# A change to a kernel

A Trainium2 kernel in raw Bass. Each change is traced through the code before it is run; then its result is given, and at the end why.

## The inputs

From the reference program:

~~~python
D_MODEL = 1024
BATCH = 1
SEQ = 1024
DEPTH = 1
HEAD_DIM = 64
DSA_HEADS = 8
IDX_HEADS = 8
IDX_DIM = 64
TOPK_MAX = 256
SWA_HEADS = 8
SWA_KV_HEADS = 2
WINDOW = 128
BLOCK = 128
MEM_TOKENS = 256
MEM_HEADS = 4
MEM_HEAD_DIM = D_MODEL // MEM_HEADS
D_MIX = (DSA_HEADS + SWA_HEADS) * HEAD_DIM
D_FF = 4 * D_MODEL
ROPE_THETA = 10000.0
LN_EPS = 1e-5
DEEPNORM_ALPHA = (2.0 * DEPTH) ** 0.25
DEEPNORM_BETA = (8.0 * DEPTH) ** -0.25
IN_SIZES = (DSA_HEADS * HEAD_DIM, HEAD_DIM, HEAD_DIM,
            IDX_HEADS * IDX_DIM, IDX_DIM, IDX_HEADS,
            SWA_HEADS * HEAD_DIM, SWA_KV_HEADS * HEAD_DIM, SWA_KV_HEADS * HEAD_DIM)
IN_COLS = sum(IN_SIZES)
kernel_name = "hymba_dsa_swa_sink_deepnorm_layer"
_drawn_inputs = setup_inputs
def setup_inputs(seed: int = 0) -> dict:
    key = jax.random.key(seed)
    ks = jax.random.split(key, 20)
    f32 = jnp.float32
    n = lambda k, shape, s: jax.random.normal(k, shape, f32) * s
    x = n(ks[0], (BATCH, SEQ, D_MODEL), 1.0)
    mem = n(ks[1], (BATCH, MEM_TOKENS, D_MODEL), 1.0)
    positions = jnp.broadcast_to(jnp.arange(SEQ, dtype=jnp.int32)[None, :], (BATCH, SEQ))
    return {
        "x": x,
        "mem": mem,
        "positions": positions,
        "w_in": n(ks[2], (DEPTH, D_MODEL, IN_COLS), D_MODEL ** -0.5),
        "b_in": n(ks[3], (DEPTH, IN_COLS), 0.01),
        "swa_sinks": n(ks[4], (DEPTH, SWA_HEADS), 0.5),
        "w_o": n(ks[5], (DEPTH, D_MIX, D_MODEL), D_MIX ** -0.5 * DEEPNORM_BETA),
        "ln1_g": 1.0 + n(ks[6], (DEPTH, D_MODEL), 0.02),
        "ln1_b": n(ks[7], (DEPTH, D_MODEL), 0.02),
        "wq_mem": n(ks[8], (DEPTH, D_MODEL, D_MODEL), D_MODEL ** -0.5),
        "wk_mem": n(ks[9], (DEPTH, D_MODEL, D_MODEL), D_MODEL ** -0.5),
        "wv_mem": n(ks[10], (DEPTH, D_MODEL, D_MODEL), D_MODEL ** -0.5),
        "wo_mem": n(ks[11], (DEPTH, D_MODEL, D_MODEL), D_MODEL ** -0.5 * DEEPNORM_BETA),
        "ln2_g": 1.0 + n(ks[12], (DEPTH, D_MODEL), 0.02),
        "ln2_b": n(ks[13], (DEPTH, D_MODEL), 0.02),
        "w_up": n(ks[14], (DEPTH, D_MODEL, D_FF), D_MODEL ** -0.5 * DEEPNORM_BETA),
        "w_down": n(ks[15], (DEPTH, D_FF, D_MODEL), D_FF ** -0.5 * DEEPNORM_BETA),
        "ln3_g": 1.0 + n(ks[16], (DEPTH, D_MODEL), 0.02),
        "ln3_b": n(ks[17], (DEPTH, D_MODEL), 0.02),
    }
def setup_inputs(seed=0):
    import zlib
    import numpy as np
    out = dict(_drawn_inputs(seed))
    spreads = {}
    factors = {'b_in': 8.0,
     'swa_sinks': 8.0,
     'ln1_g': 2.723,
     'ln1_b': 2.851,
     'ln2_g': 7.972,
     'ln2_b': 7.419,
     'ln3_g': 8.168,
     'ln3_b': 8.213}
    for name, (base, spread) in spreads.items():
        noise = np.random.default_rng([zlib.crc32(name.encode()), seed]).standard_normal(out[name].shape)
        drawn = base * np.exp(spread * noise) if base else spread * noise
        out[name] = __import__('jax').numpy.asarray(drawn.astype(out[name].dtype))
    for name, factor in factors.items():
        out[name] = (out[name] * factor).astype(out[name].dtype)
    return out
~~~

## The kernel

This version passes the check below. Parts that the changes do not touch are left out, as marked.

~~~python
import numpy as np
import concourse.bass as bass
from concourse import mybir
from concourse.alu_op_type import AluOpType as ALU
from contextlib import ExitStack
F32 = mybir.dt.float32
F32R = mybir.dt.float32r
I32 = mybir.dt.int32
U8 = mybir.dt.uint8
U16 = mybir.dt.uint16
BF16 = mybir.dt.bfloat16
ACT = mybir.ActivationFunctionType
AX = mybir.AxisListType
P = 128
SEQ = 1024
D = 1024
FF = 4096
HEAD = 64
HEADS = 8
MEM = 256
MEM_HEADS = 4
MEM_HEAD = D // MEM_HEADS
TOPK = 256
NT = SEQ // P
NK = D // P
HALF = 512
ALPHA = 2.0 ** 0.25
# ... lines 28 to 32 left out
FIRST_TOPK_TILE = TOPK // P
V_COLS = HEADS + HEAD + 2 * HEAD
CHUNK = 2048
PIECES = 4
C_V, C_K, C_IQ, C_SQ, C_DQ = 0, 1, 2, 4, 6
C_MEM = 8
C_MIX = C_MEM + 4 * MEM_HEADS
C_G = C_MIX + 4
# ... lines 41 to 47 stand in the diff
TWO_PI = 2.0 * np.pi
PI_A = 6.28125
PI_B = float(np.float32(np.round((TWO_PI - PI_A) * 2 ** 20) / 2 ** 20))
PI_C = float(np.float32(TWO_PI - PI_A - PI_B))
ROUND = 1.5 * 2.0 ** 23
PI_DOWN = float(np.nextafter(np.float32(np.pi), np.float32(0)))
def rope_units():
    units = [(C_K, ("k", 0), hf) for hf in range(2)]
    units += [(C_IQ + m, ("iq", m), hf) for hf in range(2) for m in range(2)]
    for chunk, what in ((C_SQ, "sq"), (C_DQ, "dq")):
        for m in range(2):
            units += [(chunk + m, (what, m), hf) for hf in range(2)]
    return units
ROPE = rope_units()
# ... lines 62 to 90 left out
NS = len(BAND_HEADS)
PAIRS = HEADS // PAIR
DSA = [(i, h) for i in range(FIRST_TOPK_TILE, NT) for h in range(HEADS)]
ND = len(DSA)
BAND = 2 * P
# ... lines 96 to 103 left out
A_ATT = A_MEM + 10 * MEM_HEADS
A_UP = A_ATT + NT - FIRST_TOPK_TILE
L_ATT = 0
L_GEMM = L_ATT + ND
L_DOWN = L_GEMM + 3 * 2 * NT
# ... lines 109 to 143 left out
def product_steps():
    cost = [48, 48] + 4 * [12] + 4 * [12]
    total, at, steps = MEM_HEADS * sum(cost), 0, {}
# ... lines 147 to 150 left out
    return steps
# ... lines 152 to 154 left out
def last_uses():
    last = {}
    for r, (c, _, _) in enumerate(ROPE):
        last[c] = ("A", A_ROPE + 2 * r + 1)
    for h in range(MEM_HEADS):
        for what, use in enumerate((0, 1, 5, 9)):
            last[C_MEM + 4 * h + what] = ("A", A_MEM + 10 * h + use)
    for n in range(12):
# ... lines 163 to 174 stand in the diff
def build_layer(nc, a):
    def place(name, shape, dtype, kb):
        return nc.alloc_sbuf_tensor_at(name, shape, dtype, offset=base + int(kb * 1024))
    base = (nc.sbuf_base + 63) // 64 * 64
    ctx = ExitStack()
    with ctx:
        def sem(name):
            return ctx.enter_context(nc.semaphore(name))
        def sems(name, n):
            return [sem(f"{name}{i}") for i in range(n)]
        raw = [place(f"raw{s}", [P, CHUNK], F32, 8 * s) for s in range(2)]
        w_at = [16, 32, 80, 96]
        w_hi = [place(f"w_hi{s}", [P, CHUNK], F32R, w_at[s]) for s in range(4)]
        w_lo = [place(f"w_lo{s}", [P, CHUNK], F32R, w_at[s] + 8) for s in range(4)]
        x_hi = place("x_hi", [P, NK, SEQ], F32R, 48)
        x_lo = place("x_lo", [P, NK, SEQ], F32R, 80)
        h_buf = place("h_buf", [P, NT, D], F32, 48)
# ... lines 192 to 202 left out
        score, at = {}, 160.0
# ... lines 204 to 212 left out
        act_hi = place("act_hi", [P, NT, NK, P], F32R, 112)
        act_lo = place("act_lo", [P, NT, NK, P], F32R, 144)
# ... lines 215 to 245 left out
        p_store = place("p_store", [P, NT, HALF], F32, 176.5)
        gamma = place("gamma", [P, D], F32, 192.5)
        beta = place("beta", [P, D], F32, 196.5)
        x_res = [place(f"x_res{s}", [P, HALF], F32, 200.5 + 2 * s) for s in range(2)]
# ... lines 250 to 255 stand in the diff
        causal = place("causal", [P, 2 * P], F32, 206.5)
        bias_qk = place("bias_qk", [P, 14], F32, 207.5)
        sinks = place("sinks", [P, HEADS], F32, 207.5625)
# ... lines 259 to 273 left out
        banks = ctx.enter_context(nc.psum_tensor("banks", [P, 8 * HALF], F32))
        ring_a = [banks[:, s * HALF:(s + 1) * HALF] for s in range(2)]
        ring_l = [banks[:, (1 + s) * 2 * HALF:(2 + s) * 2 * HALF] for s in range(2)]
# ... lines 277 to 280 left out
        l_full, l_free = sems("l_full", 2), sems("l_free", 2)
        t_full, t_free = sems("t_full", 2), sems("t_free", 2)
        a_full, a_free = sems("a_full", 2), sems("a_free", 2)
        def freed(eng, sem2, n):
            if n >= 2:
                eng.wait_ge(sem2[n % 2], n // 2)
        def filled(eng, sem2, n):
            eng.wait_ge(sem2[n % 2], n // 2 + 1)
        def emptied(eng, sem2, n):
            eng.wait_ge(sem2[n % 2], n // 2 + 1)
        def chunk_used(eng, c):
            if c == C_V:
                eng.wait_ge(v_full, NT)
# ... lines 294 to 299 stand in the diff
            eng.wait_ge(sem3[n % 3], n // 3 + 1)
        def attended(eng, tile):
            if tile < N_BAND:
                eng.wait_ge(swa_multiplied, PAIRS * (tile + 1))
            else:
                filled(eng, a_full, A_ATT + tile - N_BAND)
        def normalised(eng, tile):
            if tile < N_BAND:
                eng.wait_ge(swa_free, tile + 1)
            else:
                emptied(eng, a_free, A_ATT + tile - N_BAND)
        def multiplied(eng, d):
            if d % HEADS == HEADS - 1:
                attended(eng, N_BAND + d // HEADS)
            else:
                eng.wait_ge(pv_done, d // HEADS * (HEADS - 1) + d % HEADS + 1)
# ... lines 316 to 329 left out
        x_in = sems("x_in", NK)
# ... lines 331 to 334 left out
        raw_in = sems("raw_in", 2)
        w_rounded = sem("w_rounded")
        v_w_rounded = sem("v_w_rounded")
        v_w_ready = sem("v_w_ready")
        w_ready = sem("w_ready")
# ... lines 340 to 361 left out
        ln_done = sem("ln_done")
        mem_bias_done = sem("mem_bias_done")
        mem_prob_done = sem("mem_prob_done")
        sq_done = sem("sq_done")
# ... lines 366 to 371 stand in the diff
        CONSTS = [("ident", ident), ("swa_mask", swa_mask), ("causal", causal),
                  ("bias_qk", bias_qk)]
        N_CONSTS = len(CONSTS) + 2
        def roped_split(eng, r, h):
            if r < POOL_SPLIT:
                eng.wait_ge(q_split, 2 * r + h + 1)
            else:
                eng.wait_ge(q_split_late, 2 * (r - POOL_SPLIT) + h + 1)
        def v_piece(p):
# ... lines 381 to 386 stand in the diff
        def source_of(c):
            if c < C_MEM:
                return [a["w_v"], a["w_k"], a["w_iq"][0], a["w_iq"][1], a["w_sq"][0], a["w_sq"][1],
                        a["w_dq"][0], a["w_dq"][1]][c]
            if c < C_MIX:
                h, what = divmod(c - C_MEM, 4)
                return a[("wk_mem", "wv_mem", "wq_mem", "wo_mem")[what]][h]
            if c < C_G:
                return a["w_o"][c - C_MIX]
            if c < C_MLP:
# ... lines 397 to 404 stand in the diff
            def load_gb(n):
                sp.dma_start(gamma[:], a["gamma"][n].partition_broadcast(P)).then_inc(gb_in, 16)
                sp.dma_start(beta[:], a["beta"][n].partition_broadcast(P)).then_inc(gb_in, 16)
            def load_queries(j):
# ... lines 409 to 415 left out
                for s in range(2):
                    sp.wait_ge(qk_stored[s], 64 * (units // 2))
                if j >= 3:
# ... lines 419 to 421 left out
                    elif before < N_BAND:
                        sp.wait_ge(swa_scored, PAIRS * (before + 1))
# ... lines 424 to 442 left out
            sp.dma_start(raw[0][:, 0:columns_of(0)], source_of(0)).then_inc(raw_in[0], 16)
            for k in range(4):
                sp.dma_start(x_raw[k][:], a["x_t"][k]).then_inc(x_in[k], 16)
            sp.dma_start(pos_i[:], a["positions"].partition_broadcast(P)).then_inc(pos_in, 16)
            sp.dma_start(inv_freq[:], a["inv_freq"]).then_inc(pos_in, 16)
            for k in range(4, 6):
                sp.dma_start(x_raw[k][:], a["x_t"][k]).then_inc(x_in[k], 16)
            sp.dma_start(raw[1][:], source_of(1)).then_inc(raw_in[1], 16)
            for k in range(6, NK):
                sp.dma_start(x_raw[k][:], a["x_t"][k]).then_inc(x_in[k], 16)
            sp.dma_start(b_v[:], a["bias_v"].partition_broadcast(P)).then_inc(consts_in, 16)
            sp.dma_start(sinks[:], a["sinks"].partition_broadcast(P)).then_inc(consts_in, 16)
# ... lines 455 to 461 stand in the diff
                    load_key(1, index_keys_in)
                    for j in range(N_INDEX_FIRST):
                        load_queries(j)
# ... lines 465 to 470 left out
                if c == C_MEM:
                    indexed(sp, i_full, len(IDX) - 1)
                    sp.dma_start(mem_raw[:], a["mem_t"]).then_inc(mem_in, 16)
                    for j in range(3):
                        load_queries(NT - FIRST_TOPK_TILE + j)
                if c == C_MEM + 4:
                    sp.wait_ge(wide_counted, N_EARLY_COUNTS)
# ... lines 478 to 483 left out
                if c == C_MIX + 2:
                    chunk_used(sp, C_MIX - 1)
                    for s in range(2):
                        sp.wait_ge(stored[s], 16 * 4 * MEM_HEADS)
                    attended(sp, 2 * NT - 1)
                    load_gb(0)
# ... lines 490 to 498 stand in the diff
                    sp.wait_ge(w_ready, PIECES * (c - 2))
                dst = raw[c % 2][:, 0:columns_of(c)]
# ... lines 501 to 506 stand in the diff
            sp.wait_ge(out_done, 16 * NT)
        @block.gpsimd
        def _(pool):
            def split_roped(r):
                for h in range(2):
                    pool.wait_ge(q_rounded, 2 * r + h + 1)
# ... lines 513 to 519 stand in the diff
                pool.wait_ge(raw_in[c % 2], 16 * (c // 2 + 1))
                if 2 <= c < C_MIX + 2:
                    chunk_used(pool, c - 2)
                elif C_MIX + 2 <= c < C_MIX + 4:
# ... lines 524 to 538 stand in the diff
                for n, (lh, ll, rh, rl) in enumerate(parts):
                    pe.matmul(dst, lh, rh, start=(first and n == 0), stop=False)
                    pe.matmul(dst, lh, rl, start=False, stop=False)
                    last = pe.matmul(dst, ll, rh, start=False, stop=(final and n == len(parts) - 1))
                return last
            def parts_of(c, k):
                s, n = slot_of(c), columns_of(c)
                return [w[s][:, 0:n].rearrange("p (k n) -> p k n", k=k) for w in (w_hi, w_lo)]
            wh, wl = parts_of(C_V, NK)
            for k in range(NK):
# ... lines 549 to 551 left out
                for t in range(NT):
                    tok = slice(t * P, (t + 1) * P)
                    mm = exact(v_bank[t][:, 0:V_COLS], [(x_hi[:, k, tok], x_lo[:, k, tok], wh[:, k, :], wl[:, k, :])],
                               first=(k == 0), final=(k == NK - 1))
                    if k == NK - 1:
                        mm.then_inc(v_full, 1)
            def project(r, j):
                c, _, hf = ROPE[r]
# ... lines 560 to 562 left out
                pe.wait_ge(w_ready, PIECES * c)
                freed(pe, a_free, n)
                wh, wl = parts_of(c, NK)
                col = slice(j * P, (j + 1) * P)
                tok = slice(hf * HALF, (hf + 1) * HALF)
                for k in range(NK):
                    mm = exact(ring_a[n % 2][:], [(wh[:, k, col], wl[:, k, col], x_hi[:, k, tok], x_lo[:, k, tok])],
                               first=(k == 0), final=(k == NK - 1))
                    if k == NK - 1:
                        mm.then_inc(a_full[n % 2], 1)
# ... lines 573 to 580 left out
            def split_scores(dst, q, key, k0, width):
                for lo in range(0, width, HALF):
                    hi = min(lo + HALF, width)
                    pe.matmul(dst[:, lo:hi], q, key_hi[key][:, k0 + lo:k0 + hi], start=True, stop=False)
                    mm = pe.matmul(dst[:, lo:hi], q, key_lo[key][:, k0 + lo:k0 + hi], start=False, stop=True)
# ... lines 586 to 683 left out
            def turn_probs(d):
                nk = DSA[d][0] + 1
                pe.wait_ge(prob_done, NS + d + 1)
                for g in range((nk + 3) // 4):
                    m = T_DSA[d] + g
                    freed(pe, t_free, m)
                    for j in range(4 * g, min(4 * g + 4, nk)):
                        mm = pe.transpose(ring_t[m % 2][:, (j % 4) * P:(j % 4 + 1) * P],
                                          prob[d % 2][:, j * P:(j + 1) * P], ident[:])
                    mm.then_inc(t_full[m % 2], 1)
            def times_values(d):
# ... lines 695 to 700 left out
                for j in range(i + 1):
                    mm = pe.matmul(ring_a[m % 2][:, h * HEAD:(h + 1) * HEAD], prob_t[d % 2][:, j * P:(j + 1) * P],
                                   v_all[:, j, HEADS:HEADS + HEAD], start=(j == 0), stop=(j == i))
                mm.then_inc(a_full[m % 2] if h == HEADS - 1 else pv_done, 1)
            def turn_tile(n, block_of):
                for g in range(2):
                    freed(pe, t_free, n + g)
                    for j in range(4):
                        mm = pe.transpose(ring_t[(n + g) % 2][:, j * P:(j + 1) * P],
                                          block_of(4 * g + j), ident[:])
                    mm.then_inc(t_full[(n + g) % 2], 1)
# ... lines 712 to 715 left out
            def turn_result(stage, t):
                n = T_STAGE + 2 * (stage * NT + t)
                if stage == 1:
                    pe.wait_ge(mem_prob_done, NT + t + 1)
                    turn_tile(n, lambda k: p_store[:, t, k * P:(k + 1) * P] if k < 4
                              else p_work[t % 2][:, (k - 4) * P:(k - 3) * P])
                else:
                    pe.wait_ge(ln_done, (stage // 2) * NT + t + 1)
                    turn_tile(n, lambda k: h_buf[:, t, k * P:(k + 1) * P])
            def act_split(stage, t):
                n = T_O + 2 * t if stage == 0 else T_STAGE + 2 * ((stage - 1) * NT + t)
                emptied(pe, t_free, n)
                emptied(pe, t_free, n + 1)
            def product(g):
                stage, ch, t = g // (2 * NT), g // NT % 2, g % NT
                n = L_GEMM + g
                c = C_MIX + 4 * stage + 2 * ch
                pe.wait_ge(w_ready, PIECES * (c + 1))
                act_split(stage, t)
                freed(pe, l_free, n)
                for kh in range(2):
                    wh, wl = parts_of(c + kh, 4)
                    mm = exact(ring_l[n % 2][:, 0:HALF],
                               [(act_hi[:, t, 4 * kh + k, :], act_lo[:, t, 4 * kh + k, :],
# ... lines 740 to 791 stand in the diff
                    mm.then_inc(l_full[n % 2], 1)
            project_pairs(0, len(ROPE))
            for n in range(NS + ND + 3):
                if n < NS:
                    swa_scores(n)
                elif n < NS + ND:
# ... lines 798 to 815 left out
            for g in range(N_GEMM):
                product(g)
                if g + 2 < NT:
# ... lines 819 to 834 stand in the diff
            act.wait_ge(raw_in[0], 16)
            for p in range(PIECES):
                col = v_piece(p)
                act.activation(w_hi[0][:, col], raw[0][:, col], ACT.Copy).then_inc(v_w_rounded, 1)
            for k in range(NK):
                act.wait_ge(x_in[k], 16)
                act.activation(x_hi[:, k, :], x_raw[k][:], ACT.Copy).then_inc(x_hi_done, 1)
# ... lines 842 to 846 left out
            def round_roped(r, h):
# ... lines 848 to 851 left out
                act.activation(q_hi[h][:], roped[r % 2][h][:], ACT.Copy).then_inc(q_rounded, 1)
            def store_roped(r, part, h):
                _, what, hf = ROPE[r]
                row = (BIAS_COLUMN[what] + h) * P
                tok = slice(hf * HALF, (hf + 1) * HALF)
                if part == 0:
                    act.wait_ge(q_rounded, 2 * r + h + 1)
                    src = q_hi[h][:].bitcast(F32)
                else:
                    roped_split(act, r, h)
                    src = roped[r % 2][h][:]
                act.dma_start(qk_dram[part, row:row + P, tok], src).then_inc(qk_stored[r % 2], 16)
            def count_scores(q):
                c = COUNTS[q][0]
                i = FIRST_TOPK_TILE + c
                if BEFORE[q] is None:
                    act.wait_ge(trial_ready, EARLY_TILES.index(c) + 1)
# ... lines 869 to 1017 left out
            def load_x(g):
                ch, t = divmod(g, NT)
# ... lines 1020 to 1032 left out
            for g in range(N_GEMM):
                stage, ch, t = g // (2 * NT), g // NT % 2, g % NT
                if stage == 1:
# ... lines 1036 to 1040 left out
                    for hh in range(2):
                        col = slice(hh * MEM, (hh + 1) * MEM)
                        e = act.activation(dst[:, col], ring_l[n % 2][:, col], ACT.Exp, scale=MEM_SCALE,
                                           bias=mem_bias[g % 2][:, hh:hh + 1],
                                           accum_out=mem_sum[g % 2][:, hh:hh + 1])
                    e.then_inc(l_free[n % 2], 1)
# ... lines 1047 to 1050 left out
                if stage != 1 and ch == 1:
                    root(stage // 2 * NT + t)
                if transposed_at(g):
                    s, tt = transposed_at(g)
# ... lines 1055 to 1086 stand in the diff
                round_hidden(q)
            for t in range(4, NT):
                root(2 * NT + t)
        @block.vector
        def _(dve):
            steps = [0]
            def chain(ins):
                steps[0] += 1
                ins.then_inc(dve_step, 1)
                dve.wait_ge(dve_step, steps[0])
            def then(ins):
                steps[0] += 1
                ins.then_inc(dve_step, 1)
# ... lines 1100 to 1503 left out
            def mem_probs(g):
                ch, t = divmod(g - 2 * NT, NT)
# ... lines 1506 to 1515 left out
            for g in range(N_GEMM + 2):
                stage, ch, t = g // (2 * NT), g // NT % 2, g % NT
# ... lines 1518 to 1521 left out
                if stage == 0:
                    dve.wait_ge(x_res_in[g % 2], 16 * (g // 2 + 1))
                    dve.scalar_tensor_tensor(out=h_buf[:, t, col], in0=x_res[g % 2][:], scalar=ALPHA,
                                             in1=ring_l[n % 2][:, 0:HALF], op0=ALU.mult, op1=ALU.add)\
                        .then_inc(l_free[n % 2], 1)
# ... lines 1527 to 1534 left out
                elif stage == 2:
                    dve.wait_ge(ln_done, t + 1)
                    dve.scalar_tensor_tensor(out=h_buf[:, t, col], in0=h_buf[:, t, col], scalar=ALPHA,
                                             in1=ring_l[n % 2][:, 0:HALF], op0=ALU.mult, op1=ALU.add)\
                        .then_inc(l_free[n % 2], 1)
# ... lines 1540 to 1545 left out
                if before >= 0:
# ... lines 1547 to 1549 left out
                    elif bs in (0, 2) and bch == 1:
                        norm(bs // 2 * NT + bt, bt)
                if transposed_at(g):
                    s, tt = transposed_at(g)
                    low_groups(T_STAGE + 2 * (s * NT + tt), tt, 2 * NT + 2 * (s * NT + tt))
            def square(q):
                emptied(dve, a_free, A_UP + q)
# ... lines 1557 to 1590 stand in the diff
                    split_hidden(q)
                if u == N_SINGLE:
                    for q in (2 * u + 4, 2 * u + 5):
# ... lines 1594 to 1601 stand in the diff
                        for q in (2 * u + 4, 2 * u + 5):
                            split_hidden(q)
                    if t:
                        norm(2 * NT + t - 1, t - 1)
            norm(3 * NT - 1, NT - 1)
INPUTS = ("x", "x_t", "mem_t", "positions", "w_v", "w_k", "w_iq", "w_dq", "w_sq", "bias_qk", "bias_v", "sinks",
          "wk_mem", "wv_mem", "wq_mem", "wo_mem", "w_o", "w_up", "w_down", "gamma", "beta",
# ... lines 1609 to 1618 left out
    at = np.cumsum([0, HEADS * HEAD, HEAD, HEAD, HEADS * HEAD, HEAD, HEADS, HEADS * HEAD, 2 * HEAD, 2 * HEAD])
# ... lines 1620 to 1640 left out
    g["w_up"] = np.stack([k_tiles(w_up[0][:, f * 256:(f + 1) * 256]).reshape(P, -1) for f in range(N_FF)])
    g["w_down"] = np.stack([k_tiles(w_down[0][f * 256:(f + 1) * 256]).reshape(P, -1) for f in range(N_FF)])
# ... lines 1643 to 1665 left out
~~~

## The check

Each version is built for the chip and then run in the instruction-level simulator with its race detector on. The run must end, and the outputs must be finite and agree with the reference within bounds. A version can fail by a data race, a semaphore race, a deadlock, NaN or inf, wrong values, a read of memory that it has not written, or a refusal by the build. The simulator fills memory that was never written with NaN and refuses most reads of bytes that still belong to an earlier tile. The race detector takes semaphore waits and drains, with what follows from them, as order. Queue order serves between TensorE's matmuls and transposes, except in the row-tile case below; on another engine it does not order a compute instruction's write after an earlier compute instruction's read, whatever the distance. It also counts as data races, when nothing orders them, two engines on one PSUM bank and 32-partition quadrant, reads included; two matmuls from different row tiles of one tiling mode into one bank and quadrant; and two Pool instructions in which different Q7 cores both read or both write the same 16 partitions, the cores being counted from each operand's start partition. A wait on an engine's compute instruction covers its earlier compute instructions. Most reads of SBUF or PSUM bytes last written under another tensor's name are refused, padding included.

## Change 1, to the kernel above

~~~diff
--- before.py
+++ after.py
@@ -41,7 +41,8 @@
 C_U = C_G + 4
 C_MLP = C_U + 4
 N_FF = FF // 256
-N_CHUNKS = C_MLP + 2 * N_FF
+N_PAIRS = N_FF // 2 - 1
+C_LAST = C_MLP + N_FF
 UNITS = [(f, hf) for f in range(N_FF - 2) for hf in range(2)]
 N_SINGLE = len(UNITS)
 UNITS += [(f, hf) for hf in range(2) for f in (N_FF - 2, N_FF - 1)]
@@ -163,12 +164,24 @@
         stage, ch = divmod(n // 2, 2)
         last[C_MIX + n] = ("L", L_GEMM + 16 * stage + 8 * ch + NT - 1)
     for f in range(N_FF):
-        last[C_MLP + 2 * f] = ("A", A_UP + 2 * UNITS.index((f, 1)) + 1)
-        if f < N_FF - 2:
-            last[C_MLP + 2 * f + 1] = ("L", L_DOWN + 8 * f + 7)
+        last[C_MLP + f] = ("A", A_UP + 2 * UNITS.index((f, 1)) + 1)
     return last
 LAST_USE = last_uses()
 N_GEMM = 3 * 2 * NT
+SEVEN = (6, 3, 5, 4, 1, 2, 7)
+HIDDEN = {1: ((0, 0), (1, 1), ALU.add), 2: ((1, 0), (1, 1), ALU.add), 3: ((0, 0),), 4: ((1, 1),),
+          5: ((0, 0), (0, 1), ALU.add), 6: ((1, 0), (0, 0), ALU.subtract), 7: ((0, 1), (1, 1), ALU.subtract)}
+DOWN = {1: ((0, 0), (1, 1), ALU.add), 2: ((0, 0),), 3: ((0, 1), (1, 1), ALU.subtract),
+        4: ((1, 0), (0, 0), ALU.subtract), 5: ((1, 1),), 6: ((0, 0), (0, 1), ALU.add), 7: ((1, 0), (1, 1), ALU.add)}
+RESULT = {1: ((0, 0, 1), (1, 1, 1)), 2: ((1, 0, 1), (1, 1, -1)), 3: ((0, 1, 1), (1, 1, 1)),
+          4: ((0, 0, 1), (1, 0, 1)), 5: ((0, 0, -1), (0, 1, 1)), 6: ((1, 1, 1),), 7: ((0, 0, 1),)}
+N_SEVEN = 7 * N_PAIRS
+def number(p, m):
+    return 7 * p + SEVEN.index(m)
+def sums_through(x, table):
+    return sum(len(table[SEVEN[y % 7]]) == 3 for y in range(x + 1))
+def last_writer(x, hf, ch):
+    return next((y for y in range(x - 1, -1, -1) if any(r[0:2] == (hf, ch) for r in RESULT[SEVEN[y % 7]])), None)
 def transposed_at(g):
     stage, t = divmod(g - NT - 2, 2 * NT)
     return (stage, t) if 0 <= stage < 3 and 0 <= t < NT else None
@@ -250,6 +263,11 @@
         p_work = [place(f"p_work{s}", [P, HALF], F32, 200.5 + 2 * s) for s in range(2)]
         hid_hi = [place(f"hid_hi{s}", [P, 2, HALF], F32R, 176.5 + 8 * s) for s in range(2)]
         hid_lo = [place(f"hid_lo{s}", [P, 2, HALF], F32R, 180.5 + 8 * s) for s in range(2)]
+        raw_up = place("raw_up", [P, CHUNK], F32, 96)
+        seven_hi = [place(f"seven_hi{s}", [P, 2, HALF], F32R, 80 + 8 * s) for s in range(2)]
+        seven_lo = [place(f"seven_lo{s}", [P, 2, HALF], F32R, 84 + 8 * s) for s in range(2)]
+        hidden = {(hf, j): place(f"hidden{hf}{j}", [P, 2, HALF], F32, (104, 192.5)[j] + 4 * hf)
+                  for hf in range(2) for j in range(2)}
         relu_buf = [place(f"relu_buf{s}", [P, HALF], F32, 200.5 + 2 * s) for s in range(2)]
         ident = place("ident", [P, P], F32, 204.5)
         swa_mask = place("swa_mask", [P, 2 * P], F32, 205.5)
@@ -294,6 +312,7 @@
                 return
             ring, n = LAST_USE[c]
             filled(eng, a_full if ring == "A" else l_full, n)
+        ring_m = [banks[:, (2 + s) * HALF:(3 + s) * HALF] for s in range(6)]
         ring_s = [banks[:, (2 + s) * HALF:(3 + s) * HALF] for s in range(3)]
         swa_out = banks[:, 5 * HALF:6 * HALF]
         def indexed(eng, sem3, n):
@@ -366,6 +385,14 @@
         hid_hi_done = sem("hid_hi_done")
         hid_ready = sem("hid_ready")
         out_done = sem("out_done")
+        raw_up_in = sem("raw_up_in")
+        seven_step = sem("seven_step")
+        seven_ready = sem("seven_ready")
+        hidden_summed = sem("hidden_summed")
+        hidden_rounded = sem("hidden_rounded")
+        hidden_ready = sem("hidden_ready")
+        seven_full = sem("seven_full")
+        seven_added = sem("seven_added")
         qk_dram = nc.dram_tensor("qk_dram", [2, 14 * P, SEQ], F32, kind="Internal").ap()
         g_dram = nc.dram_tensor("g_dram", [NK, P, D], F32, kind="Internal").ap()
         u_dram = nc.dram_tensor("u_dram", [NK, P, D], F32, kind="Internal").ap()
@@ -381,6 +408,8 @@
             n = NK * V_COLS // PIECES
             return slice(p * n, (p + 1) * n)
         def slot_of(c):
+            if C_MLP <= c < C_LAST:
+                return (c - C_MLP) % 2
             return c % 2 if c < C_MIX else (c - C_MIX) % 4
         def columns_of(c):
             return NK * V_COLS if c == C_V else CHUNK
@@ -397,8 +426,10 @@
                 dram = g_dram if c < C_U else u_dram
                 ch, kh = divmod((c - C_G) % 4, 2)
                 return dram[4 * kh:4 * kh + 4, :, ch * HALF:(ch + 1) * HALF].rearrange("k p n -> p k n")
-            f, what = divmod(c - C_MLP, 2)
-            return a[("w_up", "w_down")[what]][f]
+            return a["w_up"][c - C_MLP]
+        def multiplied_seven(eng, x):
+            if x >= 0:
+                eng.wait_ge(seven_full, 4 * (x + 1))
         block = ctx.enter_context(nc.Block())
         @block.sync
         def _(sp):
@@ -455,7 +486,7 @@
             for name, tile in CONSTS:
                 sp.dma_start(tile[:], a[name]).then_inc(consts_in, 16)
             att_loaded = 3
-            for c in range(2, N_CHUNKS):
+            for c in range(2, C_MLP + 2):
                 if c == C_DQ:
                     for s in range(2):
                         sp.wait_ge(qk_stored[s], 64)
@@ -490,9 +521,6 @@
                 if c == C_U + 1:
                     sp.wait_ge(ln_done, NT)
                     load_gb(1)
-                if c == C_MLP + 2:
-                    sp.wait_ge(ln_done, 2 * NT)
-                    load_gb(2)
                 if c == 2:
                     sp.wait_ge(v_w_ready, PIECES)
                 else:
@@ -501,6 +529,31 @@
                 if C_G <= c < C_MLP:
                     dst = dst.rearrange("p (k n) -> p k n", k=4)
                 sp.dma_start(dst, source_of(c)).then_inc(raw_in[c % 2], 16)
+            def load_up(f):
+                if f == 2:
+                    chunk_used(sp, C_MLP - 1)
+                else:
+                    sp.wait_ge(w_ready, PIECES * (C_MLP + f - 1))
+                sp.dma_start(raw_up[:], a["w_up"][f]).then_inc(raw_up_in, 16)
+            def load_down(f):
+                if f < 2:
+                    sp.wait_ge(w_ready, PIECES * (C_MLP + f))
+                else:
+                    sp.wait_ge(seven_ready, number(f // 2 - 1, (2, 7)[f % 2]) + 1)
+                sp.dma_start(raw[f % 2][:], a["w_down"][f]).then_inc(raw_in[f % 2], 16)
+            load_down(0)
+            load_down(1)
+            load_up(2)
+            load_up(3)
+            for p in range(1, N_PAIRS):
+                load_up(2 * p + 2)
+                load_down(2 * p)
+                load_down(2 * p + 1)
+                load_up(2 * p + 3)
+            load_down(N_FF - 2)
+            load_down(N_FF - 1)
+            sp.wait_ge(hidden_ready, 2 * N_SEVEN)
+            load_gb(2)
             for t in range(NT):
                 sp.wait_ge(ln_done, 2 * NT + t + 1)
                 sp.dma_start(a["out"][t], h_buf[:, t, :]).then_inc(out_done, 16)
@@ -513,7 +566,17 @@
                     pool.tensor_tensor(roped[r % 2][h][:].bitcast(F32R), roped[r % 2][h][:],
                                        q_hi[h][:].bitcast(F32), ALU.subtract).then_inc(q_split_late, 1)
             split_before = {C_DQ: (7,), C_DQ + 1: (8, 9), C_MEM: (10, 11), C_MEM + 1: (12,), C_MEM + 2: (13,)}
-            for c in range(1, N_CHUNKS):
+            def split_weights(c, s, n, source):
+                for p in range(PIECES):
+                    col = slice(p * n // PIECES, (p + 1) * n // PIECES)
+                    pool.tensor_scalar(w_hi[s][:, col], source[:, col], 1.0, 1.0, ALU.mult, ALU.mult)\
+                        .then_inc(w_rounded, 1)
+                for p in range(PIECES):
+                    col = slice(p * n // PIECES, (p + 1) * n // PIECES)
+                    pool.wait_ge(w_rounded, PIECES * (c - 1) + p + 1)
+                    pool.tensor_tensor(w_lo[s][:, col], source[:, col], w_hi[s][:, col].bitcast(F32),
+                                       ALU.subtract).then_inc(w_ready, 1)
+            for c in range(1, C_MLP + 2):
                 s, n = slot_of(c), columns_of(c)
                 for r in split_before.get(c, ()):
                     split_roped(r)
@@ -524,15 +587,50 @@
                     attended(pool, 2 * NT - 1)
                 elif c >= C_MIX + 4:
                     chunk_used(pool, c - 4)
-                for p in range(PIECES):
-                    col = slice(p * n // PIECES, (p + 1) * n // PIECES)
-                    pool.tensor_scalar(w_hi[s][:, col], raw[c % 2][:, col], 1.0, 1.0, ALU.mult, ALU.mult)\
-                        .then_inc(w_rounded, 1)
-                for p in range(PIECES):
-                    col = slice(p * n // PIECES, (p + 1) * n // PIECES)
-                    pool.wait_ge(w_rounded, PIECES * (c - 1) + p + 1)
-                    pool.tensor_tensor(w_lo[s][:, col], raw[c % 2][:, col], w_hi[s][:, col].bitcast(F32),
-                                       ALU.subtract).then_inc(w_ready, 1)
+                split_weights(c, s, n, raw[c % 2])
+            steps = [0]
+            def chain(ins):
+                steps[0] += 1
+                ins.then_inc(seven_step, 1)
+                pool.wait_ge(seven_step, steps[0])
+            def split_up(f):
+                pool.wait_ge(raw_up_in, 16 * (f - 1))
+                chunk_used(pool, C_MLP + f - 2)
+                split_weights(C_MLP + f, f % 2, CHUNK, raw_up)
+            def form_weights(p, m):
+                x = number(p, m)
+                s = x % 2
+                down = {(j, ch): raw[j][:].rearrange("q (k n) -> q k n", k=2)[:, :, ch * HALF:(ch + 1) * HALF]
+                        for j in range(2) for ch in range(2)}
+                for j in range(2):
+                    pool.wait_ge(raw_in[j], 16 * ((C_MLP + 2) // 2 + 1 + p))
+                if x < 2:
+                    chunk_used(pool, C_MLP - 2)
+                multiplied_seven(pool, x - 2)
+                source = down[DOWN[m][0]]
+                if len(DOWN[m]) == 3:
+                    chain(pool.tensor_tensor(seven_lo[s][:].bitcast(F32), source, down[DOWN[m][1]], DOWN[m][2]))
+                    source = seven_lo[s][:].bitcast(F32)
+                chain(pool.tensor_scalar(seven_hi[s][:], source, 1.0, 1.0, ALU.mult, ALU.mult))
+                pool.tensor_tensor(seven_lo[s][:], source, seven_hi[s][:].bitcast(F32), ALU.subtract)\
+                    .then_inc(seven_ready, 1)
+            for p in range(N_PAIRS):
+                if p:
+                    form_weights(p - 1, 2)
+                    form_weights(p - 1, 7)
+                split_up(2 * p + 2)
+                form_weights(p, 6)
+                form_weights(p, 3)
+                form_weights(p, 5)
+                form_weights(p, 4)
+                split_up(2 * p + 3)
+                form_weights(p, 1)
+            form_weights(N_PAIRS - 1, 2)
+            form_weights(N_PAIRS - 1, 7)
+            for j in range(2):
+                pool.wait_ge(raw_in[j], 16 * ((C_MLP + 2) // 2 + 1 + N_PAIRS))
+                multiplied_seven(pool, N_SEVEN - 1)
+                split_weights(C_LAST + j, 2 + j, CHUNK, raw[j])
         @block.tensor
         def _(pe):
             def exact(dst, parts, first=True, final=True):
@@ -740,52 +838,57 @@
                                  wh[:, k, :], wl[:, k, :]) for k in range(4)],
                                first=(kh == 0), final=(kh == 1))
                 mm.then_inc(l_full[n % 2], 1)
-            def up(u):
+            def up(u, j):
                 f, hf = UNITS[u]
-                wh, wl = parts_of(C_MLP + 2 * f, NK)
-                pe.wait_ge(w_ready, PIECES * (C_MLP + 2 * f))
-                if f == 0:
+                wh, wl = parts_of(C_MLP + f, NK)
+                pe.wait_ge(w_ready, PIECES * (C_MLP + f))
+                if f == 0 and j == 0:
                     for t in range(4 * hf, 4 * hf + 4):
                         act_split(3, t)
+                n = A_UP + 2 * u + j
+                freed(pe, a_free, n)
+                col = slice(j * P, (j + 1) * P)
+                tiles = slice(4 * hf, 4 * hf + 4)
+                exact(ring_a[n % 2][:], [(wh[:, k, col], wl[:, k, col],
+                                          act_hi[:, tiles, k, :], act_lo[:, tiles, k, :])
+                                         for k in range(NK)]).then_inc(a_full[n % 2], 1)
+            def up_pair(u):
                 for j in range(2):
-                    n = A_UP + 2 * u + j
-                    freed(pe, a_free, n)
-                    col = slice(j * P, (j + 1) * P)
-                    tiles = slice(4 * hf, 4 * hf + 4)
-                    exact(ring_a[n % 2][:], [(wh[:, k, col], wl[:, k, col],
-                                              act_hi[:, tiles, k, :], act_lo[:, tiles, k, :])
-                                             for k in range(NK)]).then_inc(a_full[n % 2], 1)
-            def down(u):
-                f = u // 2
-                wh, wl = parts_of(C_MLP + 2 * f + 1, 2)
-                pe.wait_ge(w_ready, PIECES * (C_MLP + 2 * f + 1))
-                pe.wait_ge(hid_ready, 2 * u + 2)
+                    up(u, j)
+            def seventh(p, m):
+                x = number(p, m)
+                s = x % 2
+                pe.wait_ge(seven_ready, x + 1)
+                pe.wait_ge(hidden_ready, 2 * x + 2)
+                if x == 0:
+                    for g in (N_GEMM - 2, N_GEMM - 1):
+                        emptied(pe, l_free, L_GEMM + g)
                 for tt in range(4):
-                    n = L_DOWN + 4 * u + tt
-                    freed(pe, l_free, n)
+                    g = 4 * x + tt
+                    if g >= 6:
+                        pe.wait_ge(seven_added, g - 5)
                     tok = slice(tt * P, (tt + 1) * P)
-                    for half in range(2):
-                        col = slice(half * HALF, (half + 1) * HALF)
-                        mm = exact(ring_l[n % 2][:, col],
-                                   [(hid_hi[u % 2][:, j, tok], hid_lo[u % 2][:, j, tok],
-                                     wh[:, j, col], wl[:, j, col]) for j in range(2)])
-                    mm.then_inc(l_full[n % 2], 1)
+                    exact(ring_m[g % 6][:], [(hid_hi[s][:, k, tok], hid_lo[s][:, k, tok],
+                                              seven_hi[s][:, k, :], seven_lo[s][:, k, :])
+                                             for k in range(2)]).then_inc(seven_full, 1)
             def down_pair(u):
                 parts = []
                 for v in (u, u + 1):
-                    c = C_MLP + 2 * UNITS[v][0] + 1
-                    parts.append((hid_hi[v % 2], hid_lo[v % 2]) + tuple(parts_of(c, 2)))
-                    pe.wait_ge(w_ready, PIECES * c)
-                pe.wait_ge(hid_ready, 2 * u + 2)
+                    j = UNITS[v][0] % 2
+                    parts.append((hid_hi[v % 2], hid_lo[v % 2]) +
+                                 tuple(w[2 + j][:].rearrange("p (k n) -> p k n", k=2) for w in (w_hi, w_lo)))
+                    pe.wait_ge(w_ready, PIECES * (C_LAST + j))
+                pe.wait_ge(hid_ready, 2 * (u - N_SINGLE) + 2)
+                pe.wait_ge(seven_added, 4 * N_SEVEN)
                 for tt in range(4):
-                    n = L_DOWN + 4 * N_SINGLE + 4 * ((u - N_SINGLE) // 2) + tt
+                    n = L_DOWN + 4 * ((u - N_SINGLE) // 2) + tt
                     freed(pe, l_free, n)
                     tok = slice(tt * P, (tt + 1) * P)
                     for half in range(2):
                         col = slice(half * HALF, (half + 1) * HALF)
                         for v, (hh, hl, wh, wl) in enumerate(parts):
                             if tt == 0 and half == 0 and v == 1:
-                                pe.wait_ge(hid_ready, 2 * u + 4)
+                                pe.wait_ge(hid_ready, 2 * (u - N_SINGLE) + 4)
                             mm = exact(ring_l[n % 2][:, col],
                                        [(hh[:, j, tok], hl[:, j, tok], wh[:, j, col], wl[:, j, col])
                                         for j in range(2)], first=(v == 0), final=(v == 1))
@@ -819,16 +922,32 @@
                     turn_o(g + 2)
                 if transposed_at(g):
                     turn_result(*transposed_at(g))
-            up(0)
-            for g in (N_GEMM, N_GEMM + 1):
-                turn_result(*transposed_at(g))
-            for u in range(N_SINGLE):
-                up(u + 1)
-                down(u)
+            for p in range(N_PAIRS):
+                up_pair(4 * p)
+                if p:
+                    seventh(p - 1, 1)
+                else:
+                    for g in (N_GEMM, N_GEMM + 1):
+                        turn_result(*transposed_at(g))
+                up_pair(4 * p + 1)
+                if p:
+                    seventh(p - 1, 2)
+                    seventh(p - 1, 7)
+                up_pair(4 * p + 2)
+                seventh(p, 6)
+                seventh(p, 3)
+                up_pair(4 * p + 3)
+                seventh(p, 5)
+                seventh(p, 4)
+            up(N_SINGLE, 0)
+            seventh(N_PAIRS - 1, 1)
+            up(N_SINGLE, 1)
+            seventh(N_PAIRS - 1, 2)
+            seventh(N_PAIRS - 1, 7)
             for u in (N_SINGLE, N_SINGLE + 2):
-                up(u + 1)
+                up_pair(u + 1)
                 if u == N_SINGLE:
-                    up(u + 2)
+                    up_pair(u + 2)
                 down_pair(u)
         @block.scalar
         def _(act):
@@ -1055,32 +1174,48 @@
                     round_groups(T_STAGE + 2 * (s * NT + tt), tt)
             def rectify(q):
                 filled(act, a_full, A_UP + q)
-                if q >= 2:
-                    act.wait_ge(hid_ready, q - 1)
+                if q >= 2 * N_SINGLE + 2:
+                    act.wait_ge(hid_ready, q - 2 * N_SINGLE - 1)
                 act.activation(relu_buf[q % 2][:], ring_a[(A_UP + q) % 2][:], ACT.Relu)\
                     .then_inc(a_free[(A_UP + q) % 2], 1)
             def round_hidden(q):
-                act.wait_ge(sq_done, q + 1)
+                act.wait_ge(sq_done, q - 2 * N_SINGLE + 1)
                 act.activation(hid_hi[q // 2 % 2][:, q % 2, :], relu_buf[q % 2][:], ACT.Copy)\
                     .then_inc(hid_hi_done, 1)
-            for q in range(2):
-                rectify(q)
+            def round_seventh(p, m):
+                x = number(p, m)
+                multiplied_seven(act, x - 2)
+                if len(HIDDEN[m]) == 3:
+                    act.wait_ge(hidden_summed, sums_through(x, HIDDEN))
+                for j in range(2):
+                    source = hid_lo[x % 2][:, j, :].bitcast(F32)
+                    if len(HIDDEN[m]) == 1:
+                        hf, odd = HIDDEN[m][0]
+                        emptied(act, a_free, A_UP + 2 * (4 * p + 2 * odd + hf) + j)
+                        source = hidden[hf, odd][:, j, :]
+                    act.activation(hid_hi[x % 2][:, j, :], source, ACT.Copy).then_inc(hidden_rounded, 1)
             for g in (N_GEMM, N_GEMM + 1):
                 s, tt = transposed_at(g)
                 round_groups(T_STAGE + 2 * (s * NT + tt), tt)
-            for q in range(2):
+            for p in range(N_PAIRS):
+                for m in SEVEN:
+                    if (p, m) == (N_PAIRS - 1, 7):
+                        for q in (2 * N_SINGLE, 2 * N_SINGLE + 1):
+                            rectify(q)
+                    round_seventh(p, m)
+            multiplied_seven(act, N_SEVEN - 1)
+            for q in (2 * N_SINGLE, 2 * N_SINGLE + 1):
                 round_hidden(q)
-            for u in range(N_SINGLE + 1):
-                for q in (2 * u + 2, 2 * u + 3):
-                    rectify(q)
-                    round_hidden(q)
+            for q in (2 * N_SINGLE + 2, 2 * N_SINGLE + 3):
+                rectify(q)
+                round_hidden(q)
             u = N_SINGLE + 2
             for q in (2 * u, 2 * u + 1):
                 rectify(q)
             for t in range(4):
                 root(2 * NT + t)
             for q in (2 * u, 2 * u + 1):
-                filled(act, l_full, L_DOWN + 4 * N_SINGLE + 3)
+                filled(act, l_full, L_DOWN + 3)
                 round_hidden(q)
             for q in (2 * u + 2, 2 * u + 3):
                 rectify(q)
@@ -1557,34 +1692,107 @@
                 dve.tensor_tensor(relu_buf[q % 2][:], relu_buf[q % 2][:], relu_buf[q % 2][:], ALU.mult)\
                     .then_inc(sq_done, 1)
             def split_hidden(q):
-                dve.wait_ge(hid_hi_done, q + 1)
+                dve.wait_ge(hid_hi_done, q - 2 * N_SINGLE + 1)
                 dve.tensor_tensor(hid_lo[q // 2 % 2][:, q % 2, :], relu_buf[q % 2][:],
                                   hid_hi[q // 2 % 2][:, q % 2, :].bitcast(F32), ALU.subtract)\
                     .then_inc(hid_ready, 1)
-            for q in range(2):
+            def square_up(p, hf, odd, j):
+                n = A_UP + 2 * (4 * p + 2 * odd + hf) + j
+                filled(dve, a_full, n)
+                src = ring_a[n % 2][:]
+                dve.scalar_tensor_tensor(out=hidden[hf, odd][:, j, :], in0=src, scalar=0.0, in1=src,
+                                         op0=ALU.max, op1=ALU.mult).then_inc(a_free[n % 2], 1)
+            def sum_hidden(p, m):
+                x = number(p, m)
+                first, second, op = HIDDEN[m]
+                for hf, odd in (first, second):
+                    emptied(dve, a_free, A_UP + 2 * (4 * p + 2 * odd + hf))
+                    emptied(dve, a_free, A_UP + 2 * (4 * p + 2 * odd + hf) + 1)
+                multiplied_seven(dve, x - 2)
+                dve.tensor_tensor(hid_lo[x % 2][:].bitcast(F32), hidden[first][:], hidden[second][:], op)\
+                    .then_inc(hidden_summed, 1)
+            def low_hidden(p, m, halves=range(2)):
+                x = number(p, m)
+                for j in halves:
+                    dve.wait_ge(hidden_rounded, 2 * x + j + 1)
+                    source = hid_lo[x % 2][:, j, :].bitcast(F32)
+                    if len(HIDDEN[m]) == 1:
+                        source = hidden[HIDDEN[m][0]][:, j, :]
+                    dve.tensor_tensor(hid_lo[x % 2][:, j, :], source, hid_hi[x % 2][:, j, :].bitcast(F32),
+                                      ALU.subtract).then_inc(hidden_ready, 1)
+            def add_seventh(p, m, tiles=range(4)):
+                x = number(p, m)
+                for tt in tiles:
+                    g = 4 * x + tt
+                    dve.wait_ge(seven_full, g + 1)
+                    for hf, ch, way in RESULT[m]:
+                        out = h_buf[:, 4 * hf + tt, ch * HALF:(ch + 1) * HALF]
+                        y = last_writer(x, hf, ch)
+                        if y is None:
+                            dve.wait_ge(ln_done, NT + 4 * hf + tt + 1)
+                            ins = dve.scalar_tensor_tensor(out=out, in0=out, scalar=ALPHA, in1=ring_m[g % 6][:],
+                                                           op0=ALU.mult, op1=ALU.add if way > 0 else ALU.subtract)
+                        else:
+                            dve.wait_ge(seven_added, 4 * y + tt + 1)
+                            ins = dve.tensor_tensor(out, out, ring_m[g % 6][:], ALU.add if way > 0 else ALU.subtract)
+                    ins.then_inc(seven_added, 1)
+            for p in range(N_PAIRS):
+                square_up(p, 0, 0, 0)
+                if p:
+                    low_hidden(p - 1, 2)
+                square_up(p, 0, 0, 1)
+                if p:
+                    add_seventh(p - 1, 1)
+                    sum_hidden(p - 1, 7)
+                square_up(p, 1, 0, 0)
+                if p:
+                    low_hidden(p - 1, 7)
+                square_up(p, 1, 0, 1)
+                if p:
+                    add_seventh(p - 1, 2)
+                sum_hidden(p, 6)
+                if p:
+                    add_seventh(p - 1, 7, range(0, 2))
+                low_hidden(p, 6)
+                if p:
+                    add_seventh(p - 1, 7, range(2, 4))
+                else:
+                    dve.wait_ge(ln_done, 2 * NT)
+                square_up(p, 0, 1, 0)
+                low_hidden(p, 3)
+                square_up(p, 0, 1, 1)
+                add_seventh(p, 6)
+                sum_hidden(p, 5)
+                add_seventh(p, 3, range(0, 2))
+                low_hidden(p, 5)
+                add_seventh(p, 3, range(2, 4))
+                square_up(p, 1, 1, 0)
+                low_hidden(p, 4, range(0, 1))
+                square_up(p, 1, 1, 1)
+                add_seventh(p, 5, range(0, 1))
+                low_hidden(p, 4, range(1, 2))
+                add_seventh(p, 5, range(1, 4))
+                sum_hidden(p, 1)
+                add_seventh(p, 4, range(0, 2))
+                low_hidden(p, 1)
+                add_seventh(p, 4, range(2, 4))
+                sum_hidden(p, 2)
+            p = N_PAIRS - 1
+            low_hidden(p, 2)
+            add_seventh(p, 1)
+            sum_hidden(p, 7)
+            for q in (2 * N_SINGLE, 2 * N_SINGLE + 1):
                 square(q)
-            for q in range(2):
+            low_hidden(p, 7)
+            add_seventh(p, 2)
+            add_seventh(p, 7)
+            for q in (2 * N_SINGLE, 2 * N_SINGLE + 1):
                 split_hidden(q)
-            def add_down(n, t, first):
+            def add_down(n, t):
                 filled(dve, l_full, n)
-                if first:
-                    dve.wait_ge(ln_done, NT + t + 1)
-                    dve.scalar_tensor_tensor(out=h_buf[:, t, :], in0=h_buf[:, t, :], scalar=ALPHA,
-                                             in1=ring_l[n % 2][:], op0=ALU.mult, op1=ALU.add)\
-                        .then_inc(l_free[n % 2], 1)
-                else:
-                    emptied(dve, l_free, n - 8)
-                    dve.tensor_tensor(h_buf[:, t, :], h_buf[:, t, :], ring_l[n % 2][:], ALU.add)\
-                        .then_inc(l_free[n % 2], 1)
-            for u in range(N_SINGLE):
-                square(2 * u + 2)
-                split_hidden(2 * u + 2)
-                square(2 * u + 3)
-                f, hf = divmod(u, 2)
-                for tt in range(4):
-                    if tt == 1:
-                        split_hidden(2 * u + 3)
-                    add_down(L_DOWN + 4 * u + tt, 4 * hf + tt, f == 0)
+                dve.wait_ge(seven_added, 4 * N_SEVEN)
+                dve.tensor_tensor(h_buf[:, t, :], h_buf[:, t, :], ring_l[n % 2][:], ALU.add)\
+                    .then_inc(l_free[n % 2], 1)
             for u in (N_SINGLE, N_SINGLE + 2):
                 for q in (2 * u + 2, 2 * u + 3):
                     square(q)
@@ -1594,8 +1802,8 @@
                         square(q)
                 for tt in range(4):
                     t = 2 * (u - N_SINGLE) + tt
-                    n = L_DOWN + 4 * N_SINGLE + t
-                    add_down(n, t, False)
+                    n = L_DOWN + t
+                    add_down(n, t)
                     emptied(dve, l_free, n)
                     moments(2 * NT + t, t)
                     if u == N_SINGLE and tt == 3:
~~~

### Trace

1. Hunks in order.
- Constants: `N_PAIRS` = 7, C_MLP = 36, `C_LAST` = 52, N_SINGLE = 28.
- Tables SEVEN, HIDDEN, DOWN and RESULT are added, with `number`, `sums_through` and `last_writer`.
- SBUF aliases (KB): raw_up 96, seven_hi/lo 80..96, hidden(hf,0) 104..112, hidden(hf,1) 192.5..200.5.
- PSUM: `ring_m` covers banks 2..7.
- Eight semaphores are added. `slot_of` gives slot f%2 to up chunks.
- SP: load_up and load_down; load_gb(2) moves later.
- Pool: split_weights, split_up and form_weights.
- PE: up(u, j), seventh, and a new down_pair.
- ACT: rectify only for q >= 56, plus round_seventh.
- DVE: square_up, sum_hidden, low_hidden, add_seventh and add_down.

2. Does the seven-product algebra hold? With A = hidden[hf, odd] and B = down[odd, ch], the products are M1=(A00+A11)(B00+B11), M2=(A10+A11)B00, M3=A00(B01-B11), M4=A11(B10-B00), M5=(A00+A01)B11, M6=(A10-A00)(B00+B01) and M7=(A01-A11)(B10+B11). RESULT gives C00=M1+M4-M5+M7, C01=M3+M5, C10=M2+M4 and C11=M1-M2+M3+M6, all correct. The first writer of C00 is M5 with sign minus: `op1=... ALU.subtract` forms ALPHA*out - M5, as needed.

3. Raw loads. Chunks 36 and 37 bring each raw_in to 16*19. load_down(0) and load_down(1) make it 16*20, and form_weights at p=0 waits 16*(38//2+1+0) = 320. At p=6 it waits 16*26, and the last split waits 16*27. Overwriting raw[0] waits for m=2 and raw[1] for m=7. Those are the last DOWN entries reading each, in order 6,3,5,4,1,2,7. The count and the reuse agree.

4. raw_up overlays w_hi[3]. load_up(2) waits `chunk_used(sp, C_MLP - 1)`, which is L_GEMM+47, the last product. Later loads wait w_ready of the previous up chunk. split_up(f) waits 16*(f-1) and the use of chunk f-2: slot 0 for f=2, after unit 1. w_rounded counts stay contiguous through 51, then 52 and 53.

5. The seven buffers overlay slot 2. `if x < 2: chunk_used(pool, C_MLP - 2)` guards the first writes and multiplied_seven(x-2) the later ones. In-place seven_lo follows a `chain`. At the end w_hi[3] overwrites raw_up, which Pool itself read in split_up(15). The chain wait in form_weights(6, 1) covers those earlier Pool reads, so this write-after-read is ordered. Slot 2 and w_lo[3] (over hidden) follow `multiplied_seven(pool, N_SEVEN - 1)`, behind which PE had waited hidden_ready.

6. hidden(·,0) overlays w_lo[3]. The first square_up waits a_full of unit 0, which PE finishes after product 47. hidden(·,1) overlays gamma and beta. `dve.wait_ge(ln_done, 2 * NT)` stands before square_up(0,0,1,0), and load_gb(2) waits hidden_ready 98, the last possible. Both hold as printed; the body of norm is left out.

7. PSUM. x=0 uses banks 2..5 after l_free of the last two gemms. g=4 and g=5 use banks 6 and 7. If ring_t lies there (its line is left out), unit 1's act_split for t=4..7 has waited t_free. g=6 waits seven_added 1, freeing bank 2; g=8 waits 3. down_pair waits seven_added 196. ring_a in the pair phase is read by DVE alone.

8. Circular waits, p=0. PE runs units 0,1,2, then x=0,1, unit 3, then x=2,3. Pool's form for m=5 waits seven_full 4, from x=0. DVE adds M6 before summing M5 (x=2, same wait), low 4 waits ACT, which waits x=1. For p=1, unit 4 needs chunk 38, made by split_up(2) after unit 1. Then M1 precedes unit 5 and DVE's sum 7 waits x=4. split_up(4) waits unit 5, ahead of M2 and M7. At p=6, up(28,0) precedes M1 and up(28,1) precedes M2. ACT's rectify(56), rectify(57) come after rounding M2, whose x=47 wait is for x=45. No cycle appears.

9. DVE reuse on one queue. square_up(1;0,0,0) rewrites hidden(0,0), read by sum_hidden(0,1). low_hidden(0,1) waited for ACT's rounding, which waited for that sum. hidden(1,0) is likewise protected by low_hidden(0,2) before it. add_seventh waits seven_added 4y+tt+1 for its last writer. Counters hidden_summed (6,5,1,2,7) match `sums_through`. The rebased tail counts q-55 start at 1 for q=56.

10. Operand legality of the new square:
`src = ring_a[n % 2][:]` and
`dve.scalar_tensor_tensor(out=hidden[hf, odd][:, j, :], in0=src, scalar=0.0, in1=src, op0=ALU.max, op1=ALU.mult)`.
ring_a is a slice of `banks`, an nc.psum_tensor, so in0 and in1 are both tensor streams from PSUM. Is that allowed when they are the same bytes? The Trainium skill's PSUM page says a VectorE instruction may take at most one tensor input from PSUM. With two, the second reads as zeros and no error is raised. Its exemptions are pointer scalars and the MATCH_VALUE_LOAD pairs; in1 here is a [P, 512] tensor, so neither applies. The replaced code had ACT put Relu into SBUF relu_buf, and DVE squared that with both inputs in SBUF. Every pair-phase unit, 0..27, goes through the new instruction.

11. Consequence. On the chip max(x,0)*0 = 0, so hidden would be zero for f=0..13 and the MLP would lose 14 of 16 blocks. In a checked build the instruction breaks an operand rule and would be refused before any run. Which layer enforces this is not printed.

12. Remaining operands. add_seventh takes one PSUM input and h_buf from SBUF. Pool touches only SBUF. Seventh's F32R operands are written by rounding instructions as F32R. Shapes [P,2,512] agree.

13. Weighing. Synchronisation, aliasing, counts and algebra close. The single fault is square_up's pair of PSUM inputs, present on every schedule and met when the instruction is built. The forecast is a refusal for an illegal operand. Wrong values follow if only the chip's behaviour is modelled, and a pass if the rule is not modelled at all.

Verdict before the run: the build refuses it (chance of passing: 36 in 100).

### Result

The version was refused by the build.

~~~text
AssertionError: scalar_tensor_tensor: in0 and in1 cannot both be in PSUM; an instruction reads at most one non-scalar input from PSUM (copy one to SBUF first)
  line 1871, in kernel: build_layer(nc, aps)
  line 1225, in build_layer: @block.vector
  line 1740, in _: square_up(p, 0, 0, 0)
  line 1703, in square_up: dve.scalar_tensor_tensor(out=hidden[hf, odd][:, j, :], in0=src, scalar=0.0, in1=src,
~~~

## Trying a fix

Step 10 found it: the refused `scalar_tensor_tensor` in `square_up` has `in0` and `in1` both as `src` in `ring_a`. One must come from SBUF, so `hidden` first takes the rectified block; a chained multiply then reads PSUM once. No other printed place repeats it.

~~~diff
--- before.py
+++ after.py
@@ -1701,6 +1701,7 @@
                 filled(dve, a_full, n)
                 src = ring_a[n % 2][:]
-                dve.scalar_tensor_tensor(out=hidden[hf, odd][:, j, :], in0=src, scalar=0.0, in1=src,
-                                         op0=ALU.max, op1=ALU.mult).then_inc(a_free[n % 2], 1)
+                dst = hidden[hf, odd][:, j, :]
+                chain(dve.tensor_scalar(dst, src, 0.0, 1.0, ALU.max, ALU.mult))
+                dve.tensor_tensor(dst, dst, src, ALU.mult).then_inc(a_free[n % 2], 1)
             def sum_hidden(p, m):
                 x = number(p, m)
~~~

max(x, 0) times x is the same square, each instruction reads PSUM once, and `a_free` still rises only after the last read and write. `chain` orders the in-place multiply behind the first write, and adds 56 counts to `dve_step`. No buffer is added, and earlier readers of `hidden` are already waited for. The risk is a race or deadlock in the new schedule that the refusal hid; the recount of waits found none, so a pass is likely. Chance of passing: 82 in 100.

The patched version was refused by the build.

~~~text
DOES NOT COMPILE: [INTERNAL_ERROR] [NCC_INLA001] Unhandled exception with message: === BIR verification failed ===
Reason: Instruction output is consumed by FP32r matmult I-7386 but is not rounded to FP32r
Instruction: I-1228
Opcode: TensorTensor
Instruction Source: (TensorTensor: I-1228)Source Kernel "kernel:"File "kernel.py",line 612
Output index: 0
Argument AP:
Access Pattern: [[1024,128],[1,1024]]
Offset: 0
Memory Location: {seven_lo0_172}@SB<0,102528>(128x4096)#Internal DebugInfo: <seven_lo0_172||[128, 2, 512]>
[cut]
~~~

### A second try, on top of the first

The first fault is gone: `square_up` passes the build, and a fault it hid now shows. The message, cut at its end, calls TensorTensor I-1228, line 612, an unrounded producer of `seven_lo0` for FP32r matmult I-7386. In `form_weights` the raw sum goes into `seven_lo[s][:].bitcast(F32)`; the tensor is later rewritten as F32R for `seventh`, but the verifier judges this writer too. `sum_hidden` makes the same slip with `hid_lo`. Writing the sum as F32R would round away the low part. So the sums need F32 tensors of their own. `seven_sum` and `hid_sum`, at the addresses of `seven_lo` and `hid_lo`, keep space and waits; `h_buf` over `x_hi` already shows such an overlay. Each sum is read under its own name before the low part replaces it.

~~~diff
--- before.py
+++ after.py
@@ -267,4 +267,6 @@
         seven_hi = [place(f"seven_hi{s}", [P, 2, HALF], F32R, 80 + 8 * s) for s in range(2)]
         seven_lo = [place(f"seven_lo{s}", [P, 2, HALF], F32R, 84 + 8 * s) for s in range(2)]
+        seven_sum = [place(f"seven_sum{s}", [P, 2, HALF], F32, 84 + 8 * s) for s in range(2)]
+        hid_sum = [place(f"hid_sum{s}", [P, 2, HALF], F32, 180.5 + 8 * s) for s in range(2)]
         hidden = {(hf, j): place(f"hidden{hf}{j}", [P, 2, HALF], F32, (104, 192.5)[j] + 4 * hf)
                   for hf in range(2) for j in range(2)}
@@ -610,6 +612,6 @@
                 source = down[DOWN[m][0]]
                 if len(DOWN[m]) == 3:
-                    chain(pool.tensor_tensor(seven_lo[s][:].bitcast(F32), source, down[DOWN[m][1]], DOWN[m][2]))
-                    source = seven_lo[s][:].bitcast(F32)
+                    chain(pool.tensor_tensor(seven_sum[s][:], source, down[DOWN[m][1]], DOWN[m][2]))
+                    source = seven_sum[s][:]
                 chain(pool.tensor_scalar(seven_hi[s][:], source, 1.0, 1.0, ALU.mult, ALU.mult))
                 pool.tensor_tensor(seven_lo[s][:], source, seven_hi[s][:].bitcast(F32), ALU.subtract)\
@@ -1189,5 +1191,5 @@
                     act.wait_ge(hidden_summed, sums_through(x, HIDDEN))
                 for j in range(2):
-                    source = hid_lo[x % 2][:, j, :].bitcast(F32)
+                    source = hid_sum[x % 2][:, j, :]
                     if len(HIDDEN[m]) == 1:
                         hf, odd = HIDDEN[m][0]
@@ -1711,5 +1713,5 @@
                     emptied(dve, a_free, A_UP + 2 * (4 * p + 2 * odd + hf) + 1)
                 multiplied_seven(dve, x - 2)
-                dve.tensor_tensor(hid_lo[x % 2][:].bitcast(F32), hidden[first][:], hidden[second][:], op)\
+                dve.tensor_tensor(hid_sum[x % 2][:], hidden[first][:], hidden[second][:], op)\
                     .then_inc(hidden_summed, 1)
             def low_hidden(p, m, halves=range(2)):
@@ -1717,5 +1719,5 @@
                 for j in halves:
                     dve.wait_ge(hidden_rounded, 2 * x + j + 1)
-                    source = hid_lo[x % 2][:, j, :].bitcast(F32)
+                    source = hid_sum[x % 2][:, j, :]
                     if len(HIDDEN[m]) == 1:
                         source = hidden[HIDDEN[m][0]][:, j, :]
~~~

Every writer of `seven_lo` and `hid_lo` now writes F32R, so the verifier has no unrounded producer left in either. Addresses, sizes and semaphore counts stay, and each low part still covers exactly the element it reads. The risks are the name check on the in-place subtract, which reads the sum's name and writes the low part's over the same bytes, and a race in a schedule that has not yet run. Neither shows in the recount. Chance of passing: 80 in 100.

The patched version passed the check.

The first repair alone got past the builder's assertion and met the verifier's refusal. The pass is for both together, and the patched version was not run on a chip. The patch cures both faults: `square_up` reads PSUM once per instruction, and the raw sums no longer share a tensor with matmul operands. The second repair changes only the tensor names: the same instructions write the same bytes in the same order. It meets the verifier's rule and changes no computed value, because the rounded low part already replaced each raw sum before `seventh` read it. It gives up the single fused square for two chained instructions on each of 56 blocks, a wait that the in-place multiply needs. ACT stays out of the square, as the change intended, and no other printed place needs mending.

## Why change 1 failed

A VectorE instruction may take at most one non-scalar input from PSUM; the builder's assertion and the Trainium skill's PSUM page give the same limit, and equal bytes are no exemption. Before the change ACT wrote Relu into SBUF `relu_buf`, and DVE squared that buffer.

The second refusal rests on another rule: in a tensor that an FP32r matmul reads, a TensorTensor output is refused if it is not rounded to FP32r, and a later rounded write over the same bytes does not excuse it. The old code had no such writer here: `hid_lo` received only the F32R low part, and the sums that now pass through the `bitcast(F32)` views came with the change.

On a chip. The build refuses this version, so no program exists and nothing reaches a chip.

The trace in hindsight. The forecast of a refusal was right, and step 10 decided it, by following `src` to `banks` and rejecting the idea that equal operands are exempt. The message settles the doubt in step 11, "Which layer enforces this is not printed": the builder's assertion does.

Step 13 calls this "The single fault", and the second run shows another one. Step 12 says that the operands of `seventh` "are written by rounding instructions as F32R". That holds for the last writer of each, but `seven_lo` and `hid_lo` also had an F32 writer, the raw sum. Step 5 came close to it with "In-place seven_lo follows a `chain`", and asked only about order.

The failing version was never run, so its refusal tests none of steps 3 to 9. The patched version keeps the algebra, the raw loads and the order of the products, and its pass supports what those steps say of them. Step 6 still rests on the left-out body of `norm`, and step 7 leaves the place of `ring_t` open; the pass shows no fault at either.

To carry over. When a change makes a VectorE instruction read a matmul result, as when it fuses an activation and a square, trace every tensor input to its memory: two non-scalar inputs from PSUM are refused, even when they are the same slice. When it uses an F32R matmul operand as scratch through a `bitcast(F32)`, check every writer of that tensor, not only the last.
